# A change to a kernel

A Trainium2 kernel in Tile for eight cores. Each change is traced through the code before it is run; then its result is given, and at the end why.

## The inputs

From the reference program:

~~~python
D_MODEL = 1024
BATCH = 1
SEQ = 512
DEPTH = 2
N_A_LAYERS = DEPTH // 2
N_B_LAYERS = DEPTH - N_A_LAYERS
SSM_EXPAND = 2
SSM_D_INNER = SSM_EXPAND * D_MODEL
SSM_HEAD_DIM = 64
SSM_HEADS = SSM_D_INNER // SSM_HEAD_DIM
SSM_GROUPS = 4
SSM_HEADS_PER_GROUP = SSM_HEADS // SSM_GROUPS
SSM_STATE = 128
SSM_CONV = 4
SSM_CHUNK = 128
SSM_CONV_DIM = SSM_D_INNER + 2 * SSM_GROUPS * SSM_STATE
SSM_IN_DIM = 2 * SSM_D_INNER + 2 * SSM_GROUPS * SSM_STATE + SSM_HEADS
SB_HEADS = 16
SB_HEAD_DIM = 64
SB_WIDTH = SB_HEADS * SB_HEAD_DIM
SB_BLOCK = 128
D_FF = 2816
FFN_CONV = 3
PLE_DIM = 256
NORM_EPS = 1e-6
SSM_NORM_EPS = 1e-5
kernel_name = "yoco_mamba2_stickbreak_hybrid"
~~~

The reference program's inputs, by name, type and shape, before any split over the cores:

~~~text
x: bfloat16 [1, 512, 1024]
p: bfloat16 [2, 1, 512, 256]
attn_norm: bfloat16 [2, 1024]
ffn_norm: bfloat16 [2, 1024]
ple_norm: bfloat16 [2, 1024]
ssm_in_proj: bfloat16 [1, 1024, 5152]
ssm_conv_w: bfloat16 [1, 4, 3072]
ssm_conv_b: bfloat16 [1, 3072]
ssm_dt_bias: bfloat16 [1, 32]
ssm_a_log: bfloat16 [1, 32]
ssm_d: bfloat16 [1, 32]
ssm_norm: bfloat16 [1, 2048]
ssm_out_proj: bfloat16 [1, 2048, 1024]
kv_norm: bfloat16 [1024]
w_kv: bfloat16 [1024, 2048]
w_q: bfloat16 [1, 1024, 1024]
w_o: bfloat16 [1, 1024, 1024]
ffn_up: bfloat16 [2, 1024, 5632]
ffn_conv_w: bfloat16 [2, 3, 5632]
ffn_conv_b: bfloat16 [2, 5632]
ffn_down: bfloat16 [2, 2816, 1024]
ple_gate: bfloat16 [2, 1024, 1024]
ple_proj: bfloat16 [2, 256, 1024]
final_norm: bfloat16 [1024]
~~~

## The kernel

This version passes the check below. Parts that the changes do not touch are left out, as marked.

~~~python
import numpy as np
import ml_dtypes
import concourse.bass as bass
from concourse import mybir
ALL8 = ("core_a", "core_b", "hbm")
G = [list(range(8))]
BF = mybir.dt.bfloat16
FH = mybir.dt.float16
F32 = mybir.dt.float32
A = mybir.ActivationFunctionType
OP = mybir.AluOpType
NCH = 4
TT = 4 // NCH
T = 128 * TT
N = 16 * TT
LEADS = (0.0, 4.0, 8.0, 16.0)
FW = 1026
def input_shard_spec():
    return {
        "ssm_dt_bias": (None, ALL8),
        "ssm_a_log": (None, ALL8),
        "ssm_d": (None, ALL8),
        "ssm_norm": (None, ALL8),
        "ssm_out_proj": (None, ALL8, None),
        "w_q": (None, None, ALL8),
        "w_o": (None, ALL8, None),
        "ffn_down": (None, ALL8, None),
    }
def _consts():
    i = np.arange(128)
    p, f = i[:, None], i[None, :]
    cols = {
        "ident": (p == f),
        "tri_le": (p <= f),
        "tri_gt": (p > f),
        "mask": np.where(p <= f, -1e30, 0.0),
        "pair": (p % 16 == f % 16) & (p // 32 == f // 32),
        "sel": (p % 16 == np.arange(16)[None, :]),
    }
    off, parts, o = {}, [], 0
    for k, v in cols.items():
        v = np.asarray(v, dtype=np.float32)
        off[k] = (o, v.shape[1])
        o += v.shape[1]
        parts.append(v)
    return off, np.concatenate(parts, axis=1).astype(ml_dtypes.bfloat16)
class _Order:
    def __init__(self):
        self.nodes, self.acc, self.bufs, self.tag, self.ready, self.head, self.exp, self.tail, self.bonus = [], {}, {}, {}, {}, True, set(), {}, 0.0
    @staticmethod
    def box(ap):
        (ps, pn), *free = ap.ap
        size = {"float32": 4, "int32": 4}.get(str(ap.dtype).split(".")[-1], 2)
        p0, f0 = divmod(ap.offset, ps)
        lo = hi = f0
        for st, n in free:
            if st < 0:
                lo += st * (n - 1)
            else:
                hi += st * (n - 1)
        return p0, p0 + pn, lo * size, (hi + 1) * size
    def tile(self, pool, bufs, shape, dt, name, tag):
        t = pool.tile(shape, dt, name=name, tag=tag)
        nm = t[:].tensor.name
        self.tag[nm] = tag
        self.bufs[tag] = bufs
        return t
    def add(self, eng, fn, outs, ins, dur, lat=0.2, merge=False, queue=False, func=None):
        outs = [a for a in outs if a.tensor.name in self.tag]
        ins = [a for a in ins if a.tensor.name in self.tag]
        prev = self.nodes[-1] if self.nodes else None
        if merge and prev and prev["eng"] == eng and prev["out"] == outs[0].tensor.name and prev["dur"] + dur < 0.7:
            n = prev
            n["fns"].append(fn)
            n["dur"] += dur
        else:
            n = dict(i=len(self.nodes), eng=eng, fns=[fn], out=outs[0].tensor.name if outs else None, dur=dur, lat=lat, deps=set(), tiles=set(), bonus=self.bonus)
            self.nodes.append(n)
        i = n["i"]
        if queue and eng in self.tail:
            n["deps"].add(self.tail[eng])
        if queue:
            self.tail[eng] = i
        if func == "Exp":
            self.exp.add(i)
        if func == "Silu":
            n["deps"] |= self.exp
        for wr, aps in ((False, ins), (True, outs)):
            for a in aps:
                nm, b = a.tensor.name, self.box(a)
                n["tiles"].add(nm)
                ws, rs = self.acc.setdefault(nm, ([], []))
                for lst in ((ws, rs) if wr else (ws,)):
                    for j, q in lst:
                        if j != i and b[0] < q[1] and q[0] < b[1] and b[2] < q[3] and q[2] < b[3]:
                            n["deps"].add(j)
                (ws if wr else rs).append((i, b))
    def issue(self):
        N = self.nodes
# ... lines 100 to 127 left out
        def lag(a, b):
            if a["eng"] == b["eng"]:
                return {"pe": 0.0, "dve": 0.1, "dma": 0.0, "dmap": 0.0}.get(a["eng"], a["lat"])
            return a["lat"]
        lags = [[lag(n, N[u]) for u in users[n["i"]]] for n in N]
        back = [[(d, lag(N[d], n)) for d in n["deps"]] for n in N]
# ... lines 134 to 137 left out
        def forward(prio):
# ... lines 139 to 145 left out
            for n in N:
                if not wait[n["i"]]:
                    avail.setdefault(n["eng"], set()).add(n["i"])
            end_all = 0.0
            while len(out) < len(N):
# ... lines 151 to 195 left out
                for u, l in zip(users[i], lags[i]):
                    at[u] = max(at[u], end + l)
                    wait[u] -= 1
                    if not wait[u]:
                        avail.setdefault(N[u]["eng"], set()).add(u)
            return end_all, out, t_of
        def backward(t_of):
# ... lines 203 to 205 left out
            for n in N:
                if not wait[n["i"]]:
                    avail.setdefault(n["eng"], set()).add(n["i"])
            for _ in N:
# ... lines 210 to 221 left out
                for d, l in back[i]:
                    at[d] = max(at[d], end + l)
                    wait[d] -= 1
                    if not wait[d]:
                        avail.setdefault(N[d]["eng"], set()).add(d)
            return late
# ... lines 228 to 244 left out
class _Engine:
    def __init__(self, order, name, eng):
        self.order, self.name, self.eng = order, name, eng
    def __getattr__(self, op):
# ... lines 249 to 271 left out
def kernel(tc, ins, outs):
# ... lines 273 to 279 left out
    with tc.sbuf_pool(name="w", bufs=1) as W, tc.sbuf_pool(name="s", bufs=2) as S, tc.psum_pool(name="ps", bufs=8) as PS:
        order = _Order()
        pe, dve, act_, pool, sp = (_Engine(order, k, e) for k, e in
                                   (("pe", nc.tensor), ("dve", nc.vector), ("act", nc.scalar), ("pool", nc.gpsimd), ("sp", nc.sync)))
        def ps(shape, dt=F32):
            return order.tile(PS, 8, shape, dt, "ps", "ps")
        def wt(name, shape, dt=BF, tag=None):
            return order.tile(W, 1, shape, dt, name, tag or name)
        def stile(shape, dt, name, tag=None):
            return order.tile(S, 2, shape, dt, name, tag or name)
        def load(q, out, in_, lat=6.0):
            row = in_.shape[-1] * 2
            n = 2
            for k in out.shape:
                n *= k
            slow = q is nc.gpsimd
            dur = 0.53 if slow else max(0.3, n / 335e3 * (2 if row < 512 else 1))
            if order.head:
                q.dma_start(out=out, in_=in_)
                order.add("dmap" if slow else "dma", lambda: None, [out], [], dur, lat if slow else 1.5, queue=True)
            else:
                order.add("dma", lambda: q.dma_start(out=out, in_=in_), [out], [], dur, 2.0)
        def ld(out, in_):
            load(nc.sync, out, in_)
        def qa(out, in_):
            load(nc.scalar, out, in_)
        def qp(out, in_, lat=6.0):
            load(nc.gpsimd, out, in_, lat)
        xt = wt("xt", [128, 4, 1024])
        cst = wt("cst", [128, table.shape[1]])
        for t0, t1 in ((0, 1), (1, 2), (2, 4)):
            qa(out=xt[:, t0:t1, :], in_=ins["x"][0, t0 * 128:t1 * 128, :].rearrange("(t p) f -> p t f", p=128))
            if t1 == 1:
                qa(out=cst[:], in_=ctab[:, :])
        uni = wt("uni", [128, 2, 128])
        pool.memset(uni[:, 0], 1.0)
        pool.memset(uni[:, 1], 1.0 / 1024)
        def C(k):
            if k in ("ones", "mean"):
                return uni[:, 0 if k == "ones" else 1]
            o, w = off[k]
            return cst[:, o:o + w]
        prm = wt("prm", [66, 128])
        hv = wt("hv", [128, 16])
        cwr = wt("cwr", [5, 512])
        qa(out=prm[0:16, :], in_=ins["attn_norm"].rearrange("l (k p) -> (l k) p", p=128))
        qp(out=hv[:, 0:4], in_=ins["ssm_dt_bias"][0:1, :].to_broadcast([128, 4]))
        qp(out=hv[:, 4:8], in_=ins["ssm_a_log"][0:1, :].to_broadcast([128, 4]))
        ppid = nc.gpsimd.partition_id()
        pid_p, grp_p = nc.gpsimd.snap(ppid), nc.gpsimd.snap(ppid // 2)
        for r0, r1, src in ((0, 4, ins["ssm_conv_w"][0]), (4, 5, ins["ssm_conv_b"])):
            qp(out=cwr[r0:r1, 0:256], in_=src[:, bass.ds(pid_p * 256, 256)], lat=9.0)
            qp(out=cwr[r0:r1, 256:512].rearrange("k (b n) -> k b n", b=2),
               in_=src[:, 2048:3072].rearrange("k (b m) -> k b m", b=2)[:, :, bass.ds(grp_p * 128, 128)], lat=9.0)
        qp(out=hv[:, 8:12], in_=ins["ssm_d"][0:1, :].to_broadcast([128, 4]), lat=9.0)
        w_in = wt("w_in", [128, 8, 768])
        w_dt = wt("w_dt", [128, 8, 4])
# ... lines 337 to 341 left out
        ld(out=w_in[:, :, 512:768], in_=ipj[:, :, bass.ds(pid * 256, 256)])
        w_out = wt("w_out", [128, 2, 1024])
        ld(out=w_out[:], in_=ins["ssm_out_proj"][0].rearrange("(i p) c -> p i c", p=128))
        for nm, r in (("ffn_norm", 16), ("ple_norm", 32)):
# ... lines 346 to 349 left out
        xo, po = [], []
# ... lines 351 to 357 left out
        w_up, w_dn, w_pg, w_pp = [], [], [], []
        def gate(dst, after):
            src = after[0:1].rearrange("p a b c -> p (a b c)")[:, 0:1] if len(after.shape) == 4 else after[0:1].rearrange("p a b -> p (a b)")[:, 0:1]
            src = src.bitcast(BF)
            order.add("dma", lambda: nc.sync.dma_start(out=dst, in_=src), [dst], [src], 0.05, 2.0)
        def load_up(l, after=()):
            u = wt(f"w_up{l}", [128, 8, 704], tag=("w_up0", "w_in")[l])
            src = ins["ffn_up"][l].rearrange("(k p) c -> p k c", p=128)
            for k in range(0, 8, 4):
                for g in range(2):
                    if after:
                        gate(u[0:1, k, g * 352:g * 352 + 1], after[k // 2 + g])
                    ld(out=u[:, k:k + 4, g * 352:(g + 1) * 352], in_=src[:, k:k + 4, bass.ds(pid * 352 + g * 2816, 352)])
            w_up.append(u)
        def load_dn(l, after=()):
            d = wt(f"w_dn{l}", [128, 3, 1024], tag=("w_dn0", "w_qkv")[l])
            for j in range(3):
                n = 128 if j < 2 else 96
                if after:
                    gate(d[0:1, j, 0:1], after[j])
                ld(out=d[0:n, j, :], in_=ins["ffn_down"][l, j * 128:j * 128 + n, :])
            w_dn.append(d)
        def load_pg(l, after=()):
            g = wt(f"w_pg{l}", [128, 8, 1024], tag="w_pg")
            src = ins["ple_gate"][l].rearrange("(k p) c -> p k c", p=128)
            for k in range(0, 8, 2):
                if after:
                    gate(g[0:1, k, 0:1], after[k // 2])
                ld(out=g[:, k:k + 2, :], in_=src[:, k:k + 2, :])
            w_pg.append(g)
        def load_pp(l, after=()):
            pp = wt(f"w_pp{l}", [128, 2, 1024])
            if after:
                gate(pp[0:1, 0, 0:1], after[0])
            ld(out=pp[:], in_=ins["ple_proj"][l].rearrange("(k p) c -> p k c", p=128))
            w_pp.append(pp)
        load_up(0)
        load_dn(0)
        load_pg(0)
        load_pp(0)
        for c in range(NCH):
            p_ = wt(f"po{c}", [N, 2, 256])
            for l in range(2):
                ld(out=p_[:, l, :], in_=ins["p"][l, 0, c * T:(c + 1) * T, :].rearrange("(t m) f -> t m f", m=128)[:, bass.ds(pid * 16, 16), :])
            po.append(p_)
        w_qkv = wt("w_qkv", [128, 8, 384])
        def load_qkv(after):
            kvs = ins["w_kv"].rearrange("(k p) c -> p k c", p=128)
            for i, src in enumerate((ins["w_q"][0].rearrange("(k p) c -> p k c", p=128), kvs[:, :, bass.ds(pid * 128, 128)], kvs[:, :, bass.ds(pid * 128 + 1024, 128)])):
                gate(w_qkv[0:1, 0, i * 128:i * 128 + 1], after[i])
                ld(out=w_qkv[:, :, i * 128:(i + 1) * 128], in_=src)
        wqh = wt("wqh", [128, 8, 384], FH, tag="xt")
        w_o = wt("w_o", [128, 1024])
        order.head = False
        idh = wt("idh", [128, 128], FH)
        prmT = wt("prmT", [128, 66], F32)
        pg64 = wt("pg64", [128, 24], F32)
# ... lines 415 to 422 left out
        def params_a(n, skip=0):
            pt = ps([128, n], BF)
            pe.transpose(pt[:], prm[0:n, :], C("ident")[0:n, 0:n])
            if skip == 0:
                dve.tensor_scalar(prmT[:, 0:8], pt[:, 0:8], 1.0 / 16, None, OP.mult)
                skip = 8
            dve.tensor_copy(prmT[:, skip:n], pt[:, skip:n])
        def params_h():
            dve.tensor_copy(hvf[:, 0:8], hv[:, 0:8])
            act_.activation(aneg[:], hvf[:, 4:8], A.Exp)
            dve.tensor_scalar(aneg[:], aneg[:], -1.0, None, OP.mult)
# ... lines 434 to 439 left out
                pool.tensor_tensor(dgc[:, j], C("ident").unsqueeze(1).to_broadcast([128, 4, 128]), cwT[:, j, 0:4].unsqueeze(2).to_broadcast([128, 4, 128]), OP.mult)
            for j in (3, 1):
                for k in range(4):
                    dve.tensor_scalar(dgc[:, j, k], C("ident"), cwT[:, j, k:k + 1], None, OP.mult)
            for h in range(2):
                pool.tensor_copy(hvf[h * 64:(h + 1) * 64, 8:10], hv[h * 64:(h + 1) * 64, 8:12].rearrange("p (i h) -> p h i", h=2)[:, h, :])
            pool.tensor_tensor(dgD[:], C("ident").unsqueeze(1).to_broadcast([128, 2, 128]), hvf[:, 8:10].unsqueeze(2).to_broadcast([128, 2, 128]), OP.mult)
        def out_params():
            params_a(66, 16)
            pool.tensor_scalar(pg64[:, 0:16], prmT[:, 32:48], 1.0 / 64, None, OP.mult)
            pool.tensor_scalar(pg64[:, 16:24], prmT[:, 56:64], 1.0 / 64, None, OP.mult)
            for i in range(2):
                pool.tensor_scalar(w_outh[:, i, :], w_out[:, i, :], prmT[:, 64 + i:65 + i], None, OP.mult)
        def ffn_params():
            pt = ps([128, 2, 3, 8])
            for gv in range(2):
                for j in range(3):
                    n = 128 if j < 2 else 96
                    pe.matmul(pt[0:n, gv, j, :], fw[:, gv, j * 128:j * 128 + n], C("ident")[0:8, 0:8], start=True, stop=True)
            for p0, p1, j0, j1 in ((0, 128, 0, 2), (0, 96, 2, 3)):
                dve.tensor_copy(fwT[p0:p1, :, j0:j1], pt[p0:p1, :, j0:j1])
        def ffn_diag(l):
            d = wt(f"dgf{l}", [128, 6, 3, 128], tag=f"dg{l}")
            for gv in range(2):
                for j in range(3):
                    n = 128 if j < 2 else 96
                    pool.tensor_tensor(d[0:n, gv * 3 + j], C("ident")[0:n].unsqueeze(1).to_broadcast([n, 3, 128]),
                                            fwT[0:n, gv, j, l * 3:l * 3 + 3].unsqueeze(2).to_broadcast([n, 3, 128]), OP.mult)
            dgf.append(d)
        def qkv_params():
            for k in range(8):
                pool.tensor_scalar(wqh[:, k, 0:128], w_qkv[:, k, 0:128], prmT[:, 8 + k:9 + k], 0.125, OP.mult, OP.mult)
                pool.tensor_scalar(wqh[:, k, 128:384], w_qkv[:, k, 128:384], prmT[:, 48 + k:49 + k], None, OP.mult)
        def gain(r):
            return prmT[:, r:r + 8]
        I32 = mybir.dt.int32
        def rsqrt(x, shape, out_=None):
            g = stile(shape, F32, name="rq_g")
            e = stile(shape, F32, name="rq_e")
            y = out_ if out_ is not None else stile(shape, F32, name="rq_y")
            dve.tensor_scalar(g[:].bitcast(I32), x[:].bitcast(I32), -0.5, 1594952294.0, OP.mult, OP.add)
            if shape[1] == 1:
                dve.scalar_tensor_tensor(e[:], in0=g[:], scalar=x[:, 0:1], in1=g[:], op0=OP.mult, op1=OP.mult)
            else:
                dve.tensor_tensor(e[:], g[:], g[:], OP.mult)
                dve.tensor_tensor(e[:], e[:], x[:], OP.mult)
            dve.scalar_tensor_tensor(e[:], in0=e[:], scalar=-2.25332035, in1=e[:], op0=OP.add, op1=OP.mult)
            dve.scalar_tensor_tensor(y[:], in0=e[:], scalar=2.28252904, in1=g[:], op0=OP.add, op1=OP.mult)
            return y
        hx = [wt(f"hx{c}", [128, 8, T], FH, tag=f"agr_k{c}") for c in range(NCH)]
        rsb = [wt(f"rsb{c}", [128, T], FH) for c in range(NCH)]
        rs0 = [wt(f"rs0{c}", [128, TT], F32) for c in range(NCH)]
        def stage0(c):
            ss = stile([128, TT], F32, name="ss")
            for t in range(TT):
                xs = xt[:, c * TT + t, :]
                junk = order.tile(W, 1, [128, 1024], BF, "junk", f"dec{2 + t % 2}")
                if (c * TT + t) % 2 == 0:
                    act_.activation(junk[:], xs, A.Square, accum_out=ss[:, t:t + 1])
                else:
                    dve.scalar_tensor_tensor(junk[:], in0=xs, scalar=1.0, in1=xs, op0=OP.mult, op1=OP.mult, accum_out=ss[:, t:t + 1])
            if c == 0:
                params_a(16)
            for t in range(TT):
                for hf in range(2):
                    pt = ps([128, 4, 128])
                    for k in range(4):
                        pe.matmul(pt[:, k, :], xt[:, c * TT + t, (hf * 4 + k) * 128:(hf * 4 + k + 1) * 128], C("ident"), start=True, stop=True)
                    if hf == 0:
                        dve.tensor_tensor(hx[c][:, 0:4, t * 128:(t + 1) * 128], pt[:], gain(0)[:, 0:4].unsqueeze(2).to_broadcast([128, 4, 128]), OP.mult)
                    else:
                        for k in range(4):
                            act_.mul(hx[c][:, 4 + k, t * 128:(t + 1) * 128], pt[:, k, :], gain(4)[:, k:k + 1])
            dve.tensor_scalar(ss[:], ss[:], 1.0 / 1024 / 256, 1e-6 / 256, OP.mult, OP.add)
            rsqrt(ss, [128, TT], rs0[c])
            dg = stile([128, TT, 128], FH, name="dgx", tag="cd")
            for t in range(TT):
                dve.tensor_scalar(dg[:, t, :], C("ident"), rs0[c][:, t:t + 1], None, OP.mult)
            pr = ps([128, TT, 128])
            pe.matmul(pr[:], C("ones"), dg[:], start=True, stop=True)
            act_.copy(rsb[c][:].rearrange("p (t a) -> p t a", t=TT), pr[:])
# ... lines 521 to 590 left out
        rcv1 = [wt(f"rcv1{c}", [128, TT, FW], FH, tag=f"rcv_o{c}") for c in range(NCH)]
        def ssd(c, t):
# ... lines 593 to 608 left out
            M = stile([128, 4, 128], FH, name="M")
# ... lines 610 to 627 left out
            if not last:
# ... lines 629 to 633 left out
                dve.tensor_copy(stateb[:], state[:])
            g2 = stile([128, 2, 128], BF, name="g2")
            act_.activation(g2[:], g[:], A.Square)
            for hf in range(2):
                p = ps([128, 512])
                for i in range(2):
                    pe.matmul(p[:], g[:, i, :], w_outh[:, i, hf * 512:(hf + 1) * 512], start=(i == 0), stop=(i == 1))
                if hf == 0:
                    act_.copy(snd1[c][:, t, 0:512], p[:])
                else:
                    dve.tensor_copy(snd1[c][:, t, 512:1024], p[:])
            pq = ps([128, 2])
            for i in range(2):
                pe.matmul(pq[:, 0:1], g2[:, i, :], C("ones")[:, 0:1], start=(i == 0), stop=(i == 1))
            s2 = snd1[c][:, t, 1024:1026].bitcast(BF)
            dve.tensor_copy(s2[:, 0:1], pq[:, 0:1])
            dve.tensor_tensor(s2[:, 1:2], pq[:, 0:1], s2[:, 0:1], OP.subtract)
        def a2a(c, snd, rcv):
            def issue():
                with tc.collective(replica_groups=G, shared_outs=[rcv[:]], sems=1, stream=f"c{c}") as cc:
                    inc = cc.remote_dma_broadcast_einops(rcv[:].rearrange("p t f -> p (t f)"), snd[:].rearrange("p t f -> p (t f)"),
                                                         remote_sem=cc.sems[0], rearrange="R (S a) f -> S (R a) f")
                    cc.wait_inc(cc.sems[0], inc, acquire=[rcv[:]])
            order.add("x", issue, [rcv[:]], [snd[:]], 0.0057 * T, 0.75)
        def gather(c, snd, rcv):
            def issue():
                with tc.collective(replica_groups=G, shared_outs=[rcv], sems=1, stream=f"c{c}") as cc:
                    inc = cc.remote_dma_broadcast_einops(rcv, snd, remote_sem=cc.sems[0], repeat="R p f -> S p R f")
                    cc.wait_inc(cc.sems[0], inc, acquire=[rcv])
            order.add("x", issue, [rcv], [snd], 0.0057 * T, 0.75)
        h = [wt(f"h{c}", [128, 8, N], F32) for c in range(NCH)]
        def residual(c):
            xp = ps([128, 8, N])
            for k in range(8):
                pe.matmul(xp[:, k, :], xo[c][:, k * 128:(k + 1) * 128], C("ident")[0:N, 0:N], start=True, stop=True)
            act_.copy(h[c][:], xp[:])
        def fold(c, rcv, sel=None):
            hp = ps([128, 8, N])
            for k in range(8):
                for t in range(TT):
                    pe.matmul(hp[:, k, t * 16:(t + 1) * 16], rcv[:, t, k * 128:(k + 1) * 128], sel[:, t, :] if sel is not None else C("sel"), start=True, stop=True)
            dve.tensor_tensor(h[c][:], h[c][:], hp[:], OP.add)
        def fold1(c):
            pr = ps([128, TT])
            for i in range(2):
                pe.matmul(pr[:], C("pair"), rcv1[c][:, :, 1024 + i:1025 + i].bitcast(BF)[:, :, 0], start=(i == 0), stop=(i == 1))
            rs = stile([128, TT], F32, name="rs1")
            dve.tensor_scalar(rs[:], pr[:], 1.0 / 512, 1e-5, OP.mult, OP.add)
            rs = rsqrt(rs, [128, TT])
            sel = stile([128, TT, 16], FH, name="selr")
            for t in range(TT):
                dve.tensor_scalar(sel[:, t, :], C("sel"), rs[:, t:t + 1], None, OP.mult)
            fold(c, rcv1[c], sel)
        def sumsq(c):
            sq = stile([128, 8, N], BF, name="sq")
            act_.activation(sq[:], h[c][:], A.Square)
            return sq
        def rowscale(c, sq, scale=1.0):
            pr = ps([128, N])
            for k in range(8):
                pe.matmul(pr[:], C("mean"), sq[:, k, :], start=(k == 0), stop=(k == 7))
            rs = stile([128, N], F32, name="rs")
            dve.tensor_scalar(rs[:], pr[:], scale ** -2, 1e-6 * scale ** -2, OP.mult, OP.add)
            return rsqrt(rs, [128, N])
        agb = {}
        def norm_gather(c, nm, grow):
            snd = wt(f"ags_{nm}{c}", [128, 8, N], FH)
            rcv = wt(f"agr_{nm}{c}", [128, 8, 8, N], FH, tag=f"agr_{nm[0]}{c}")
            sq = sumsq(c)
            src = h[c]
            if grow is not None:
                src = stile([128, 8, N], F32, name="hg")
                pool.tensor_tensor(src[:], h[c][:], gain(grow).unsqueeze(2).to_broadcast([128, 8, N]), OP.mult)
            rs = rowscale(c, sq)
            dve.tensor_tensor(snd[:], src[:], rs[:].unsqueeze(1).to_broadcast([128, 8, N]), OP.mult)
            gather(c, snd[:].rearrange("p k n -> p (k n)"), rcv[:].rearrange("p r k n -> p r (k n)"))
            agb[nm, c] = rcv
        def mov(nm, c, k):
            return agb[nm, c][:, :, k, :].rearrange("p r (t a) -> p t r a", t=TT)
        uf = [[wt(f"uf{l}{c}", [128, 6, 2 + T], FH, tag=f"uf{c}") for c in range(NCH)] for l in range(2)]
        act = [[wt(f"act{l}{c}", [128, 3, T], FH, tag=f"act{c}") for c in range(NCH)] for l in range(2)]
        def ffn(l, c, nm):
            def up(j, gv):
                n = 128 if j < 2 else 96
                u = uf[l][c][0:n, gv * 3 + j, :]
                if c == 0:
                    pool.memset(u[:, 0:2], 0.0)
                else:
                    act_.copy(u[:, 0:2], uf[l][c - 1][0:n, gv * 3 + j, T:T + 2])
                p = ps([128, T])
                for k in range(8):
                    pe.matmul(p[0:n, :].rearrange("p (t r a) -> p t r a", t=TT, r=8), w_up[l][:, k, gv * 352 + j * 128:gv * 352 + j * 128 + n], mov(nm, c, k), start=(k == 0), stop=(k == 7))
                if gv == 0:
                    act_.copy(u[:, 2:], p[0:n, :])
                else:
                    dve.tensor_copy(u[:, 2:], p[0:n, :])
            def conv(j, gv):
                n = 128 if j < 2 else 96
                p = ps([128, T])
                for k in range(3):
                    pe.matmul(p[0:n, :], dgf[l][0:n, gv * 3 + j, k, 0:n], uf[l][c][0:n, gv * 3 + j, k:k + T], start=(k == 0), stop=(k == 2))
                return p
            def glu(j):
                n = 128 if j < 2 else 96
                pg = conv(j, 0)
                pv = conv(j, 1)
                sg = stile([128, T], FH, name="sg")
                act_.activation(sg[0:n], pg[0:n, :], A.Silu, bias=fwT[0:n, 0, j, 6 + l:7 + l])
                dve.scalar_tensor_tensor(act[l][c][0:n, j, :], in0=pv[0:n, :], scalar=fwT[0:n, 1, j, 6 + l:7 + l], in1=sg[0:n], op0=OP.add, op1=OP.mult)
            for j in range(3):
                for gv in range(2):
                    up(j, gv)
                if j:
                    glu(j - 1)
            glu(2)
        def proj_send(c, nm, parts):
            snd = wt(f"snd_{nm}{c}", [128, TT, 1024], FH, tag=f"snd{c}")
            rcv = wt(f"rcv_{nm}{c}", [128, TT, 1024], FH, tag=f"rcv_{nm[:2]}{c}")
            for t in range(TT):
                for hf in range(2):
                    p = ps([128, 512])
                    for i, (lhs, rhs) in enumerate(parts):
                        pe.matmul(p[:], lhs(t), rhs(hf), start=(i == 0), stop=(i == len(parts) - 1))
                    if hf == 0:
                        act_.copy(snd[:, t, 0:512], p[:])
                    else:
                        dve.tensor_copy(snd[:, t, 512:1024], p[:])
            a2a(c, snd, rcv)
            return rcv
        def ffn_down(l, c):
            parts = []
            for j in range(3):
                n = 128 if j < 2 else 96
                parts.append((lambda t, j=j, n=n: act[l][c][0:n, j, t * 128:(t + 1) * 128],
                              lambda hf, j=j, n=n: w_dn[l][0:n, j, hf * 512:(hf + 1) * 512]))
            return (proj_send(c, f"dn{l}", parts))
        pj = {}
        def ple_proj(l, c):
            pt = ps([128, 2, N], BF)
            for k in range(2):
                pe.transpose(pt[:, k, :], po[c][:, l, k * 128:(k + 1) * 128], C("ident")[0:N, 0:N])
            pT = stile([128, 2, N], FH, name="pT")
            act_.copy(pT[:], pt[:])
            pp = ps([128, 8, N])
            for j in range(8):
                for k in range(2):
                    pe.matmul(pp[:, j, :], w_pp[l][:, k, j * 128:(j + 1) * 128], pT[:, k, :], start=(k == 0), stop=(k == 1))
            r = wt(f"pj{l}{c}", [128, 8, N], FH)
            act_.mul(r[:], pp[:], 0.5)
            pj[l, c] = r
        def ple(l, c, rcv):
            fold(c, rcv)
            hn = stile([128, 8, N], FH, name="hn", tag="hn")
            dve.tensor_tensor(hn[:], h[c][:], pg64[:, 8 * l:8 * l + 8].unsqueeze(2).to_broadcast([128, 8, N]), OP.mult)
            sq = sumsq(c)
            hp = stile([128, 8, N], F32, name="hp")
            pool.tensor_tensor(hp[:], h[c][:], pj[l, c][:], OP.add)
            rs = rowscale(c, sq, 64.0)
            pg = ps([128, 8, N])
            for j in range(8):
                for k in range(8):
                    pe.matmul(pg[:, j, :], w_pg[l][:, k, j * 128:(j + 1) * 128], hn[:, k, :], start=(k == 0), stop=(k == 7))
            tg = stile([128, 8, N], F32, name="tg", tag="hg")
            dve.tensor_tensor(tg[:], pg[:], rs[:].unsqueeze(1).to_broadcast([128, 8, N]), OP.mult)
            th = stile([128, 8, N], FH, name="thp")
            act_.activation(th[:], tg[:], A.Tanh, scale=0.5)
            dve.tensor_tensor(th[:], th[:], pj[l, c][:], OP.mult)
            dve.tensor_tensor(h[c][:], hp[:], th[:], OP.add)
        qT = [wt(f"qT{c}", [128, T], FH) for c in range(NCH)]
        kT = wt("kT", [128, 512], FH)
        vv = wt("vv", [128, 4, 128], FH)
        oT = [wt(f"oT{c}", [128, T], FH) for c in range(NCH)]
        def qkv(c):
            vT = stile([128, T], FH, name="vT", tag="sg")
            for j, dst in ((0, qT[c][:]), (1, kT[:, c * T:(c + 1) * T]), (2, vT[:])):
                p = ps([128, T])
                for k in range(8):
                    pe.matmul(p[:].rearrange("p (t r a) -> p t r a", t=TT, r=8), wqh[:, k, j * 128:(j + 1) * 128], mov("kv", c, k), start=(k == 0), stop=(k == 7))
                act_.copy(dst, p[:])
            pv = ps([128, TT, 128], FH)
            for t in range(TT):
                pe.transpose(pv[:, t, :], vT[:, t * 128:(t + 1) * 128], idh[:])
            dve.tensor_copy(vv[:, c * TT:(c + 1) * TT, :], pv[:])
        def attn(c):
            units = [(t, q_) for t in range(TT) for q_ in range(2)]
            LL = {t: (c * TT + t + 1) * 128 for t in range(TT)}
            wvs = {}
            for u in units:
                t, q_ = u
                L, hs = LL[t], slice(q_ * 64, q_ * 64 + 64)
                pz = ps([128, 512])
                pe.matmul(pz[:, 0:L], qT[c][hs, t * 128:(t + 1) * 128], kT[hs, 0:L], start=True, stop=False)
                pe.matmul(pz[:, L - 128:L], C("ident"), C("mask"), start=False, stop=True)
                kp = order.tile(W, 1, [128, 512], F32, "kp", f"dec{units.index(u) % 2}")
                act_.activation(kp[:, 0:L], pz[:, 0:L], A.Tanh, scale=0.5)
                act_.activation(kp[:, 0:L], kp[:, 0:L], A.Copy, bias=0.5, scale=-0.5)
                P = order.tile(W, 1, [128, 513], F32, "P", f"dec{2 + units.index(u) % 2}")
                pool.memset(P[:, L:L + 1], 1.0)
                dve.tensor_tensor_scan(P[:, 0:L][:, ::-1], kp[:, 0:L][:, ::-1], kp[:, 0:L][:, ::-1], 1.0, OP.mult, OP.bypass)
                wv = order.tile(W, 1, [128, 512], FH, "wv", f"wv{units.index(u) % 4}")
                dve.tensor_tensor(wv[:, 0:L], P[:, 1:L + 1], P[:, 0:L], OP.subtract)
                wvs[u] = wv
            po_ = ps([128, T])
            for u in units:
                t, q_ = u
                nb, hs = LL[t] // 128, slice(q_ * 64, q_ * 64 + 64)
                pw = ps([128, 4, 128], FH)
                for b in range(nb):
                    pe.transpose(pw[:, b, :], wvs[u][:, b * 128:(b + 1) * 128], idh[:])
                wT = stile([128, 4, 128], FH, name="wT")
                act_.copy(wT[:, 0:nb], pw[:, 0:nb])
                for b in range(nb):
                    pe.matmul(po_[hs, t * 128:(t + 1) * 128], vv[:, b, hs], wT[:, b, :], start=(b == 0), stop=(b == nb - 1))
            dve.tensor_copy(oT[c][:], po_[:])
            return (proj_send(c, "o", [(lambda t: oT[c][:, t * 128:(t + 1) * 128], lambda hf: w_o[:, hf * 512:(hf + 1) * 512])]))
        every = wt("every", [128, 8, 1024], tag="w_up0")
        def final(c):
            hn = stile([128, 8, N], FH, name="hn", tag="hn")
            dve.tensor_tensor(hn[:], h[c][:], pg64[:, 16:24].unsqueeze(2).to_broadcast([128, 8, N]), OP.mult)
            sq = sumsq(c)
            pr = ps([N, 1])
            for k in range(8):
                pe.matmul(pr[:], sq[:, k, :], C("mean")[:, 0:1], start=(k == 0), stop=(k == 7))
            pts = [ps([N, 512], FH) for _ in range(2)]
            for k in range(8):
                pe.transpose(pts[k // 4][:, k % 4 * 128:(k % 4 + 1) * 128], hn[:, k, :], idh[:])
            rs = stile([N, 1], F32, name="rsf")
            dve.tensor_scalar(rs[:], pr[:], 1.0 / 4096, 1e-6 / 4096, OP.mult, OP.add)
            rs = rsqrt(rs, [N, 1])
            snd = wt(f"fs{c}", [N, 1024], BF, tag=f"xo{c}")
            rcv = every[32 * c:32 * c + N]
            act_.mul(snd[:, 0:512], pts[0][:], rs[:, 0:1])
            dve.tensor_scalar(snd[:, 512:1024], pts[1][:], rs[:, 0:1], None, OP.mult)
            gather(c, snd[:], rcv)
            for t in range(TT):
                tt = c * TT + t
                sp.dma_start(out=out[0, tt * 128:(tt + 1) * 128, :].rearrange("(r a) f -> a r f", r=8), in_=rcv[t * 16:(t + 1) * 16])
        R = range(NCH)
        def chunks():
            for c in R:
                order.bonus = float(NCH - 1 - c)
                yield c
            order.bonus = 0.0
        act_.copy(idh[:], C("ident"))
        for c in chunks():
            stage0(c)
        params_b()
        decay()
        out_params()
        for c in chunks():
            in_proj(c)
            for t in range(TT):
                ssd(c, t)
            a2a(c, snd1[c], rcv1[c])
        load_qkv([rcv1[i * NCH // 4] for i in range(3)])
        gate(w_o[0:1, 0:1], rcv1[NCH - 1])
        ld(out=w_o[:], in_=ins["w_o"][0])
        ffn_params()
        ffn_diag(0)
        ffn_diag(1)
        for c in chunks():
            ple_proj(0, c)
            residual(c)
            fold1(c)
            norm_gather(c, "f0", 16)
        qkv_params()
        load_pp(1, [agb["f0", 0]])
        load_up(1, [agb["f0", i * NCH // 4] for i in range(4)])
        r = {}
        for c in chunks():
            ffn(0, c, "f0")
            r[c] = ffn_down(0, c)
        load_dn(1, [r[(i + 1) * NCH // 4] for i in range(3)])
        for c in chunks():
            ple(0, c, r[c])
            norm_gather(c, "kv", None)
        for c in chunks():
            ple_proj(1, c)
            qkv(c)
            r[c] = attn(c)
        load_pg(1, [r[i * NCH // 4] for i in range(4)])
        for c in chunks():
            fold(c, r[c])
            norm_gather(c, "f1", 24)
        for c in chunks():
            ffn(1, c, "f1")
            r[c] = ffn_down(1, c)
        for c in chunks():
            ple(1, c, r[c])
            final(c)
        with tc.manual_schedule(engines={mybir.EngineType.PE, mybir.EngineType.Activation, mybir.EngineType.DVE}):
            order.issue()
~~~

## The check

Each version is built for the chip and then run in the instruction-level simulator with its race detector on. The run must end, and the outputs must be finite and agree with the reference within bounds. A version can fail by a data race, a semaphore race, a deadlock, NaN or inf, wrong values, a read of memory that it has not written, or a refusal by the build. The simulator fills memory that was never written with NaN and refuses most reads of bytes that still belong to an earlier tile. Tile gives a tile its slot at its first write; tiles of one tag take their slots in the order in which the code first writes them, while other ready work may be reordered; a deadlock over slots is found when the kernel is built.

## Change 1, to the kernel above

~~~diff
--- before.py
+++ after.py
@@ -13,6 +13,7 @@
 TT = 4 // NCH
 T = 128 * TT
 N = 16 * TT
+NG = NCH // 2
 LEADS = (0.0, 4.0, 8.0, 16.0)
 FW = 1026
 def input_shard_spec():
@@ -34,9 +35,12 @@
         "tri_le": (p <= f),
         "tri_gt": (p > f),
         "mask": np.where(p <= f, -1e30, 0.0),
-        "pair": (p % 16 == f % 16) & (p // 32 == f // 32),
+        "pair": ((p % 16 == f % 16) & (p // 32 == f // 32)) / 512,
         "sel": (p % 16 == np.arange(16)[None, :]),
     }
+    for k, eps in (("eps5", 1e-5), ("eps6", 1e-6), ("eps18", 1e-6 / 4096)):
+        hi = np.float32(eps).astype(ml_dtypes.bfloat16).astype(np.float32)
+        cols[k] = np.where(p == 0, hi, np.where(p == 1, np.float32(eps) - hi, 0))
     off, parts, o = {}, [], 0
     for k, v in cols.items():
         v = np.asarray(v, dtype=np.float32)
@@ -311,12 +315,13 @@
             qa(out=xt[:, t0:t1, :], in_=ins["x"][0, t0 * 128:t1 * 128, :].rearrange("(t p) f -> p t f", p=128))
             if t1 == 1:
                 qa(out=cst[:], in_=ctab[:, :])
-        uni = wt("uni", [128, 2, 128])
+        uni = wt("uni", [128, 3, 128])
         pool.memset(uni[:, 0], 1.0)
-        pool.memset(uni[:, 1], 1.0 / 1024)
+        pool.memset(uni[:, 1], 2.0 ** -10)
+        pool.memset(uni[:, 2], 2.0 ** -22)
         def C(k):
-            if k in ("ones", "mean"):
-                return uni[:, 0 if k == "ones" else 1]
+            if k in ("ones", "mean", "mean64"):
+                return uni[:, ("ones", "mean", "mean64").index(k)]
             o, w = off[k]
             return cst[:, o:o + w]
         prm = wt("prm", [66, 128])
@@ -478,7 +483,7 @@
             e = stile(shape, F32, name="rq_e")
             y = out_ if out_ is not None else stile(shape, F32, name="rq_y")
             dve.tensor_scalar(g[:].bitcast(I32), x[:].bitcast(I32), -0.5, 1594952294.0, OP.mult, OP.add)
-            if shape[1] == 1:
+            if list(shape[1:]) == [1]:
                 dve.scalar_tensor_tensor(e[:], in0=g[:], scalar=x[:, 0:1], in1=g[:], op0=OP.mult, op1=OP.mult)
             else:
                 dve.tensor_tensor(e[:], g[:], g[:], OP.mult)
@@ -486,7 +491,8 @@
             dve.scalar_tensor_tensor(e[:], in0=e[:], scalar=-2.25332035, in1=e[:], op0=OP.add, op1=OP.mult)
             dve.scalar_tensor_tensor(y[:], in0=e[:], scalar=2.28252904, in1=g[:], op0=OP.add, op1=OP.mult)
             return y
-        hx = [wt(f"hx{c}", [128, 8, T], FH, tag=f"agr_k{c}") for c in range(NCH)]
+        hxp = [wt(f"hx{g}", [128, 2, 8, T], FH, tag=f"agr_k{g}") for g in range(NG)]
+        hx = [hxp[c // 2][:, c % 2] for c in range(NCH)]
         rsb = [wt(f"rsb{c}", [128, T], FH) for c in range(NCH)]
         rs0 = [wt(f"rs0{c}", [128, TT], F32) for c in range(NCH)]
         def stage0(c):
@@ -655,59 +661,64 @@
                                                          remote_sem=cc.sems[0], rearrange="R (S a) f -> S (R a) f")
                     cc.wait_inc(cc.sems[0], inc, acquire=[rcv[:]])
             order.add("x", issue, [rcv[:]], [snd[:]], 0.0057 * T, 0.75)
-        def gather(c, snd, rcv):
+        def gather(c, snd, rcv, w=1):
             def issue():
                 with tc.collective(replica_groups=G, shared_outs=[rcv], sems=1, stream=f"c{c}") as cc:
                     inc = cc.remote_dma_broadcast_einops(rcv, snd, remote_sem=cc.sems[0], repeat="R p f -> S p R f")
                     cc.wait_inc(cc.sems[0], inc, acquire=[rcv])
-            order.add("x", issue, [rcv], [snd], 0.0057 * T, 0.75)
-        h = [wt(f"h{c}", [128, 8, N], F32) for c in range(NCH)]
+            order.add("x", issue, [rcv], [snd], 0.0057 * T * w, 0.75)
+        hq = [wt(f"h{g}", [128, 2, 8, N], F32) for g in range(NG)]
+        h = [hq[c // 2][:, c % 2] for c in range(NCH)]
         def residual(c):
             xp = ps([128, 8, N])
             for k in range(8):
                 pe.matmul(xp[:, k, :], xo[c][:, k * 128:(k + 1) * 128], C("ident")[0:N, 0:N], start=True, stop=True)
-            act_.copy(h[c][:], xp[:])
+            act_.copy(h[c], xp[:])
         def fold(c, rcv, sel=None):
             hp = ps([128, 8, N])
             for k in range(8):
                 for t in range(TT):
                     pe.matmul(hp[:, k, t * 16:(t + 1) * 16], rcv[:, t, k * 128:(k + 1) * 128], sel[:, t, :] if sel is not None else C("sel"), start=True, stop=True)
-            dve.tensor_tensor(h[c][:], h[c][:], hp[:], OP.add)
+            dve.tensor_tensor(h[c], h[c], hp[:], OP.add)
         def fold1(c):
             pr = ps([128, TT])
             for i in range(2):
-                pe.matmul(pr[:], C("pair"), rcv1[c][:, :, 1024 + i:1025 + i].bitcast(BF)[:, :, 0], start=(i == 0), stop=(i == 1))
-            rs = stile([128, TT], F32, name="rs1")
-            dve.tensor_scalar(rs[:], pr[:], 1.0 / 512, 1e-5, OP.mult, OP.add)
-            rs = rsqrt(rs, [128, TT])
+                pe.matmul(pr[:], C("pair"), rcv1[c][:, :, 1024 + i:1025 + i].bitcast(BF)[:, :, 0], start=(i == 0), stop=False)
+            pe.matmul(pr[:], C("ones"), C("eps5").to_broadcast([128, TT]), start=False, stop=True)
+            rs = rsqrt(pr, [128, TT])
             sel = stile([128, TT, 16], FH, name="selr")
             for t in range(TT):
                 dve.tensor_scalar(sel[:, t, :], C("sel"), rs[:, t:t + 1], None, OP.mult)
             fold(c, rcv1[c], sel)
-        def sumsq(c):
-            sq = stile([128, 8, N], BF, name="sq")
-            act_.activation(sq[:], h[c][:], A.Square)
+        def sumsq(h_):
+            sq = stile([128, h_.shape[1], 8, N], BF, name=f"sq{h_.shape[1]}")
+            act_.activation(sq[:], h_, A.Square)
             return sq
-        def rowscale(c, sq, scale=1.0):
-            pr = ps([128, N])
+        def rowscale(sq, w=1):
+            pr = ps([128, w, N])
             for k in range(8):
-                pe.matmul(pr[:], C("mean"), sq[:, k, :], start=(k == 0), stop=(k == 7))
-            rs = stile([128, N], F32, name="rs")
-            dve.tensor_scalar(rs[:], pr[:], scale ** -2, 1e-6 * scale ** -2, OP.mult, OP.add)
-            return rsqrt(rs, [128, N])
+                pe.matmul(pr[:], C("mean" if w == 1 else "mean64"), sq[:, :, k, :], start=(k == 0), stop=False)
+            pe.matmul(pr[:].rearrange("p c n -> p (c n)"), C("ones"), C("eps6" if w == 1 else "eps18").to_broadcast([128, w * N]), start=False, stop=True)
+            return rsqrt(pr, [128, w, N])
         agb = {}
         def norm_gather(c, nm, grow):
             snd = wt(f"ags_{nm}{c}", [128, 8, N], FH)
             rcv = wt(f"agr_{nm}{c}", [128, 8, 8, N], FH, tag=f"agr_{nm[0]}{c}")
-            sq = sumsq(c)
-            src = h[c]
-            if grow is not None:
-                src = stile([128, 8, N], F32, name="hg")
-                pool.tensor_tensor(src[:], h[c][:], gain(grow).unsqueeze(2).to_broadcast([128, 8, N]), OP.mult)
-            rs = rowscale(c, sq)
-            dve.tensor_tensor(snd[:], src[:], rs[:].unsqueeze(1).to_broadcast([128, 8, N]), OP.mult)
+            sq = sumsq(hq[c // 2][:, c % 2:c % 2 + 1])
+            src = stile([128, 8, N], F32, name="hg")
+            pool.tensor_tensor(src[:], h[c], gain(grow).unsqueeze(2).to_broadcast([128, 8, N]), OP.mult)
+            rs = rowscale(sq)
+            dve.tensor_tensor(snd[:], src[:], rs[:].to_broadcast([128, 8, N]), OP.mult)
             gather(c, snd[:].rearrange("p k n -> p (k n)"), rcv[:].rearrange("p r k n -> p r (k n)"))
             agb[nm, c] = rcv
+        def norm_gather2(g):
+            snd = wt(f"ags_kv{g}", [128, 2, 8, N], FH)
+            rcv = wt(f"agr_kv{g}", [128, 8, 16, N], FH, tag=f"agr_k{g}")
+            rs = rowscale(sumsq(hq[g][:]), 2)
+            dve.tensor_tensor(snd[:], hq[g][:], rs[:].unsqueeze(2).to_broadcast([128, 2, 8, N]), OP.mult)
+            gather(2 * g, snd[:].rearrange("p c k n -> p (c k n)"), rcv[:].rearrange("p r k n -> p r (k n)"), 2)
+            for i in range(2):
+                agb["kv", 2 * g + i] = rcv[:, :, 8 * i:8 * i + 8]
         def mov(nm, c, k):
             return agb[nm, c][:, :, k, :].rearrange("p r (t a) -> p t r a", t=TT)
         uf = [[wt(f"uf{l}{c}", [128, 6, 2 + T], FH, tag=f"uf{c}") for c in range(NCH)] for l in range(2)]
@@ -768,37 +779,42 @@
                               lambda hf, j=j, n=n: w_dn[l][0:n, j, hf * 512:(hf + 1) * 512]))
             return (proj_send(c, f"dn{l}", parts))
         pj = {}
-        def ple_proj(l, c):
-            pt = ps([128, 2, N], BF)
-            for k in range(2):
-                pe.transpose(pt[:, k, :], po[c][:, l, k * 128:(k + 1) * 128], C("ident")[0:N, 0:N])
-            pT = stile([128, 2, N], FH, name="pT")
+        def ple_proj(l, g):
+            pt = ps([128, 2, 2, N], BF)
+            for i in range(2):
+                for k in range(2):
+                    pe.transpose(pt[:, k, i, :], po[2 * g + i][:, l, k * 128:(k + 1) * 128], C("ident")[0:N, 0:N])
+            pT = stile([128, 2, 2, N], FH, name="pT")
             act_.copy(pT[:], pt[:])
-            pp = ps([128, 8, N])
+            pp = ps([128, 2, 8, N])
             for j in range(8):
                 for k in range(2):
-                    pe.matmul(pp[:, j, :], w_pp[l][:, k, j * 128:(j + 1) * 128], pT[:, k, :], start=(k == 0), stop=(k == 1))
-            r = wt(f"pj{l}{c}", [128, 8, N], FH)
+                    pe.matmul(pp[:, :, j, :], w_pp[l][:, k, j * 128:(j + 1) * 128], pT[:, k], start=(k == 0), stop=(k == 1))
+            r = wt(f"pj{l}{g}", [128, 2, 8, N], FH)
             act_.mul(r[:], pp[:], 0.5)
-            pj[l, c] = r
-        def ple(l, c, rcv):
-            fold(c, rcv)
-            hn = stile([128, 8, N], FH, name="hn", tag="hn")
-            dve.tensor_tensor(hn[:], h[c][:], pg64[:, 8 * l:8 * l + 8].unsqueeze(2).to_broadcast([128, 8, N]), OP.mult)
-            sq = sumsq(c)
-            hp = stile([128, 8, N], F32, name="hp")
-            pool.tensor_tensor(hp[:], h[c][:], pj[l, c][:], OP.add)
-            rs = rowscale(c, sq, 64.0)
-            pg = ps([128, 8, N])
+            pj[l, g] = r
+        def gain64(r):
+            return pg64[:, r:r + 8].unsqueeze(1).unsqueeze(3).to_broadcast([128, 2, 8, N])
+        def ple(l, g, rcvs):
+            for i in range(2):
+                fold(2 * g + i, rcvs[2 * g + i])
+            sh = [128, 2, 8, N]
+            hn = stile(sh, FH, name="hn", tag="hn")
+            dve.tensor_tensor(hn[:], hq[g][:], gain64(8 * l), OP.mult)
+            sq = sumsq(hq[g][:])
+            hp = stile(sh, F32, name="hp")
+            pool.tensor_tensor(hp[:], hq[g][:], pj[l, g][:], OP.add)
+            rs = rowscale(sq, 2)
+            pg = ps(sh)
             for j in range(8):
                 for k in range(8):
-                    pe.matmul(pg[:, j, :], w_pg[l][:, k, j * 128:(j + 1) * 128], hn[:, k, :], start=(k == 0), stop=(k == 7))
-            tg = stile([128, 8, N], F32, name="tg", tag="hg")
-            dve.tensor_tensor(tg[:], pg[:], rs[:].unsqueeze(1).to_broadcast([128, 8, N]), OP.mult)
-            th = stile([128, 8, N], FH, name="thp")
+                    pe.matmul(pg[:, :, j, :], w_pg[l][:, k, j * 128:(j + 1) * 128], hn[:, :, k, :], start=(k == 0), stop=(k == 7))
+            tg = stile(sh, F32, name="tg", tag="tg")
+            dve.tensor_tensor(tg[:], pg[:], rs[:].unsqueeze(2).to_broadcast(sh), OP.mult)
+            th = stile(sh, FH, name="thp")
             act_.activation(th[:], tg[:], A.Tanh, scale=0.5)
-            dve.tensor_tensor(th[:], th[:], pj[l, c][:], OP.mult)
-            dve.tensor_tensor(h[c][:], hp[:], th[:], OP.add)
+            dve.tensor_tensor(th[:], th[:], pj[l, g][:], OP.mult)
+            dve.tensor_tensor(hq[g][:], hp[:], th[:], OP.add)
         qT = [wt(f"qT{c}", [128, T], FH) for c in range(NCH)]
         kT = wt("kT", [128, 512], FH)
         vv = wt("vv", [128, 4, 128], FH)
@@ -847,32 +863,37 @@
             dve.tensor_copy(oT[c][:], po_[:])
             return (proj_send(c, "o", [(lambda t: oT[c][:, t * 128:(t + 1) * 128], lambda hf: w_o[:, hf * 512:(hf + 1) * 512])]))
         every = wt("every", [128, 8, 1024], tag="w_up0")
-        def final(c):
-            hn = stile([128, 8, N], FH, name="hn", tag="hn")
-            dve.tensor_tensor(hn[:], h[c][:], pg64[:, 16:24].unsqueeze(2).to_broadcast([128, 8, N]), OP.mult)
-            sq = sumsq(c)
-            pr = ps([N, 1])
+        def final(g):
+            sh = [128, 2, 8, N]
+            hn = stile(sh, FH, name="hn", tag="hn")
+            dve.tensor_tensor(hn[:], hq[g][:], gain64(16), OP.mult)
+            sq = sumsq(hq[g][:])
+            pr = ps([2 * N, 1])
             for k in range(8):
-                pe.matmul(pr[:], sq[:, k, :], C("mean")[:, 0:1], start=(k == 0), stop=(k == 7))
-            pts = [ps([N, 512], FH) for _ in range(2)]
+                pe.matmul(pr[:], sq[:, :, k, :], C("mean64")[:, 0:1], start=(k == 0), stop=False)
+            pe.matmul(pr[:], C("ones")[:, 0:2 * N], C("eps18"), start=False, stop=True)
+            pts = [ps([2 * N, 512], FH) for _ in range(2)]
             for k in range(8):
-                pe.transpose(pts[k // 4][:, k % 4 * 128:(k % 4 + 1) * 128], hn[:, k, :], idh[:])
-            rs = stile([N, 1], F32, name="rsf")
-            dve.tensor_scalar(rs[:], pr[:], 1.0 / 4096, 1e-6 / 4096, OP.mult, OP.add)
-            rs = rsqrt(rs, [N, 1])
-            snd = wt(f"fs{c}", [N, 1024], BF, tag=f"xo{c}")
-            rcv = every[32 * c:32 * c + N]
+                pe.transpose(pts[k // 4][:, k % 4 * 128:(k % 4 + 1) * 128], hn[:, :, k, :], idh[:])
+            rs = rsqrt(pr, [2 * N, 1])
+            snd = wt(f"fs{g}", [2 * N, 1024], BF, tag=f"xo{2 * g}")
+            rcv = every[32 * g:32 * g + 2 * N]
             act_.mul(snd[:, 0:512], pts[0][:], rs[:, 0:1])
             dve.tensor_scalar(snd[:, 512:1024], pts[1][:], rs[:, 0:1], None, OP.mult)
-            gather(c, snd[:], rcv)
-            for t in range(TT):
-                tt = c * TT + t
-                sp.dma_start(out=out[0, tt * 128:(tt + 1) * 128, :].rearrange("(r a) f -> a r f", r=8), in_=rcv[t * 16:(t + 1) * 16])
+            gather(2 * g, snd[:], rcv, 2)
+            for i in range(2):
+                tt = 2 * g + i
+                sp.dma_start(out=out[0, tt * 128:(tt + 1) * 128, :].rearrange("(r a) f -> a r f", r=8), in_=rcv[i * 16:(i + 1) * 16])
         R = range(NCH)
         def chunks():
             for c in R:
                 order.bonus = float(NCH - 1 - c)
                 yield c
+            order.bonus = 0.0
+        def pairs():
+            for g in range(NG):
+                order.bonus = float(NCH - 2 - 2 * g)
+                yield g
             order.bonus = 0.0
         act_.copy(idh[:], C("ident"))
         for c in chunks():
@@ -891,8 +912,9 @@
         ffn_params()
         ffn_diag(0)
         ffn_diag(1)
+        for g in pairs():
+            ple_proj(0, g)
         for c in chunks():
-            ple_proj(0, c)
             residual(c)
             fold1(c)
             norm_gather(c, "f0", 16)
@@ -904,11 +926,12 @@
             ffn(0, c, "f0")
             r[c] = ffn_down(0, c)
         load_dn(1, [r[(i + 1) * NCH // 4] for i in range(3)])
+        for g in pairs():
+            ple(0, g, r)
+            norm_gather2(g)
+        for g in pairs():
+            ple_proj(1, g)
         for c in chunks():
-            ple(0, c, r[c])
-            norm_gather(c, "kv", None)
-        for c in chunks():
-            ple_proj(1, c)
             qkv(c)
             r[c] = attn(c)
         load_pg(1, [r[i * NCH // 4] for i in range(4)])
@@ -918,8 +941,8 @@
         for c in chunks():
             ffn(1, c, "f1")
             r[c] = ffn_down(1, c)
-        for c in chunks():
-            ple(1, c, r[c])
-            final(c)
+        for g in pairs():
+            ple(1, g, r)
+            final(g)
         with tc.manual_schedule(engines={mybir.EngineType.PE, mybir.EngineType.Activation, mybir.EngineType.DVE}):
             order.issue()
~~~

### Trace

1. The hunks, in order.
- `NG = NCH // 2` is 2. NCH=4, TT=1, T=128 and N=16 stay.
- `_consts`: `pair` is divided by 512; columns `eps5`, `eps6`, `eps18`, each [128,1], are added to `cst`.
- `uni` grows to three planes: 1, 2^-10 and 2^-22; `C("mean64")` names the third.
- `rsqrt`: the test becomes `list(shape[1:]) == [1]`.
- `hx` becomes views of `hxp[g]` [128,2,8,128], tags `agr_k0` and `agr_k1`.
- `gather` takes a cost weight `w`; `h` becomes views of `hq[g]` [128,2,8,16].
- `fold1` and `rowscale` add epsilon by a matmul and hand PSUM to `rsqrt`; `sumsq` takes an AP.
- `norm_gather` always applies a gain; `norm_gather2(g)` is new and gathers two chunks for "kv".
- `ple_proj`, `ple` and `final` work on pairs; `tg` gets its own tag.
- The driver uses `pairs()`, calls `norm_gather2` for kv, and moves the `ple_proj` calls.

2. Epsilon columns. Does `ones.T @ eps5` give 1e-5? `p` is [128,1]. Row 0 holds the bf16 rounding of eps, row 1 the remainder, and the rest is 0. Summing over 128 partitions gives hi+lo in every output row. The remainder is rounded to bf16 again, which is harmless. The bytes come from `qa(out=cst[:], in_=ctab[:, :])`, and the tile's width follows `table.shape[1]`, 656+3 = 659. A bf16 operand at any even byte is element-aligned. Closed.

3. `fold1`. Was 1/512 counted once? Before, `dve.tensor_scalar(rs[:], pr[:], 1.0 / 512, 1e-5, ...)`; now 1/512 sits in `pair`, exact as 2^-9, and that multiply is gone. Flags: i=0 start, i=1 neither, the epsilon matmul `stop=True`. All three write the same [128,1] columns, so epsilon accumulates where the bits are set. The value agrees with the old one.

4. PSUM into `rsqrt`. Is each operand legal for VectorE? For [128,1]: `g` reads `x` as int32 from PSUM, one tensor input; then `in0=g`, `in1=g` are SBUF and `scalar=x[:, 0:1]` is a pointer scalar in PSUM. The Trainium skill allows one PSUM tensor input per VectorE instruction and says pointer scalars do not count. For [128,1,16], `shape[1:]` is [1,16], so the else branch runs: `tensor_tensor(e, e, x)` has one PSUM input. The changed test is what keeps [128,1,16] out of the scalar branch. Legal both ways.

5. `rowscale` with w=1. `sq[:, :, k, :]` is [128,1,16], as is `pr`. Eight matmuls with 2^-10 and then `eps6` give mean+1e-6. `rs[:].to_broadcast([128, 8, N])` widens the size-1 dim. This matches the old scale=1 result for f0 and f1, both of which pass a gain row (16, 24), so dropping the `None` branch there loses nothing.

6. `rowscale` with w=2. It selects `mean64` and `eps18`. 2^-22 = 2^-10 / 4096, and epsilon is 1e-6/4096. So `rsqrt` yields 64·rsqrt(mean+1e-6). The old code reached this with `scale ** -2` at scale 64. Who calls it with w=2? `ple` does, through `rowscale(sq, 2)`, and `norm_gather2` does, through `rowscale(sumsq(hq[g][:]), 2)`.

7. `ple`: is 64 compensated? `hn` uses `gain64(8 * l)`, from `pg64`, made by `pool.tensor_scalar(pg64[:, 0:16], prmT[:, 32:48], 1.0 / 64, ...)`. 1/64 times 64 is 1. `final` uses `pg64[:, 16:24]` with `mean64`/`eps18`, as the old 1/4096 did. Both balance.

8. `norm_gather2`: is 64 compensated there? The send buffer is `dve.tensor_tensor(snd[:], hq[g][:], rs[:].unsqueeze(2)..., OP.mult)`, so `snd` = 64·h/rms, with no 1/64. The old call was `norm_gather(c, "kv", None)`, which used `rowscale(c, sq)` at scale 1 and sent h/rms. Could the weights absorb it? The consumer multiplies `mov("kv", c, k)` by `wqh`, and `qkv_params` is unchanged: `prmT[:, 8 + k:9 + k], 0.125` for q, `prmT[:, 48 + k:49 + k], None` for k and v. Rows 8–15 and 48–55 of `prmT` are plain copies in `params_a`; only rows 0–7 are scaled, by 1/16 for stage 0. The copies of the three projection results out of PSUM in `qkv` are plain `act_.copy(dst, p[:])`. Nothing printed divides by 64.

9. What follows, for chunk 0: q, k and v are each 64 times too large. `pz` is q·k, so 4096 times too large. `A.Tanh` with scale=0.5 turns this into a near step, and `kp` = 0.5-0.5·tanh sits almost at 0 or 1. The stick-breaking weights `wv` become nearly one-hot. v adds another factor 64, so `snd_o` is about 64 times an ordinary output, and `fold(c, r[c])` adds it to `h`. Chunk 3 reads the same `wqh` and a gather with the same factor, so every chunk is affected. A later norm cannot undo it, because the residual stream and the attention output are mixed before it.

10. Would this overflow instead? `snd` is fp16: normalised entries of a few units times 64 are a few hundred, below 65504. v, `oT` and `snd_o` keep one factor of 64 each. `pz` is fp32, and saturated tanh is finite; the mask's -1e30 gives kp=1. No NaN or inf is evident; unusually large drawn weights would be needed.

11. Layout of the kv gather. `snd` flattens (c,k,n) to 256 elements; `rcv` [128,8,16,16] has k index 8c+k. `rcv[:, :, 8 * i:8 * i + 8]` picks chunk 2g+i. Bytes are 8·16·16·2 = 4096, equal to `hxp[g]`, 2·8·128·2 = 4096, so tag `agr_k{g}` does not grow. Indices hold.

12. `ple_proj`. `pt[:, k, i, :]` takes po of chunk 2g+i; `pT[:, k]` is [128,2,16] and `pp[:, :, j, :]` matches. Each j finishes both k before the next `start`, and clearing bits leaves finished data alone. `pp` and `pg` take 1024 bytes, inside one bank. All of `pj[l, g]` is written before `ple` reads it.

13. `final`. `pr` [32,1] has rows ordered (chunk, token), as do the transposed `hn[:, :, k, :]` and `rcv = every[32 * g:32 * g + 2 * N]`; `rcv[i * 16:(i + 1) * 16]` goes to block 2g+i. The two groups use partitions 0–31 and 32–63. The two-level stationary pattern has 32 columns; steps inside a partition are legal.

14. Left-out lines: `in_proj` reads `hx[c]`, now an AP; `__getattr__` records operands. Neither is decided here, and neither can alter the scale in step 8.

15. Forecast: the build and run should reach the end. The certain fault, on every schedule, is the uncompensated 64 in `norm_gather2`, met when `qkv` consumes it. Expected outcome: finite outputs that miss the reference. Overflow to inf or a builder's objection to the new two-level stationary operands is possible but less likely.

Verdict before the run: it gives wrong values (chance of passing: 4 in 100).

### Result

The version was refused by the build.

~~~text
AssertionError: matmul: the stationary operand (lhsT) lowers to [[256, 128], [128, 2], [1, 16]], which must be a [K, M] pattern with exactly one free dimension (got 3 dims including the partition dim); slice or rearrange lhsT so its free dims merge (the compiler back end: "RHS AP can only have one free dimension")
~~~

## Trying a fix

The whole message concerns one `lhsT`. In `final`, `sq[:, :, k, :]` of a [128, 2, 8, 16] tile has partition step 256 over 128 rows, chunk step 8·16 = 128 over 2, and token step 1 over 16. These free dims cannot merge, contrary to step 13. Making `final` work on pairs set this off, and `hn[:, :, k, :]` in its transposes has the same pattern. Storing k outside the chunk makes 32 contiguous columns per k: `sumsq` does so for every user, and `final` does so for its own `hn`. In `ple` and `rowscale` these operands are moving, where two free dims serve. The factor 64 of step 8 is a second fault; `rowscale` needs a scale separate from its width, which avoids shrinking the fp16 weights `wqh`.

~~~diff
--- before.py
+++ after.py
@@ -692,12 +692,12 @@
             fold(c, rcv1[c], sel)
         def sumsq(h_):
-            sq = stile([128, h_.shape[1], 8, N], BF, name=f"sq{h_.shape[1]}")
-            act_.activation(sq[:], h_, A.Square)
+            sq = stile([128, 8, h_.shape[1], N], BF, name=f"sq{h_.shape[1]}")
+            act_.activation(sq[:].rearrange("p k c n -> p c k n"), h_, A.Square)
             return sq
-        def rowscale(sq, w=1):
+        def rowscale(sq, w=1, scale=1):
             pr = ps([128, w, N])
             for k in range(8):
-                pe.matmul(pr[:], C("mean" if w == 1 else "mean64"), sq[:, :, k, :], start=(k == 0), stop=False)
-            pe.matmul(pr[:].rearrange("p c n -> p (c n)"), C("ones"), C("eps6" if w == 1 else "eps18").to_broadcast([128, w * N]), start=False, stop=True)
+                pe.matmul(pr[:], C("mean" if scale == 1 else "mean64"), sq[:, k], start=(k == 0), stop=False)
+            pe.matmul(pr[:].rearrange("p c n -> p (c n)"), C("ones"), C("eps6" if scale == 1 else "eps18").to_broadcast([128, w * N]), start=False, stop=True)
             return rsqrt(pr, [128, w, N])
         agb = {}
@@ -805,5 +805,5 @@
             hp = stile(sh, F32, name="hp")
             pool.tensor_tensor(hp[:], hq[g][:], pj[l, g][:], OP.add)
-            rs = rowscale(sq, 2)
+            rs = rowscale(sq, 2, 64)
             pg = ps(sh)
             for j in range(8):
@@ -866,14 +866,14 @@
         def final(g):
             sh = [128, 2, 8, N]
-            hn = stile(sh, FH, name="hn", tag="hn")
-            dve.tensor_tensor(hn[:], hq[g][:], gain64(16), OP.mult)
+            hn = stile([128, 8, 2, N], FH, name="hn", tag="hn")
+            dve.tensor_tensor(hn[:].rearrange("p k c n -> p c k n"), hq[g][:], gain64(16), OP.mult)
             sq = sumsq(hq[g][:])
             pr = ps([2 * N, 1])
             for k in range(8):
-                pe.matmul(pr[:], sq[:, :, k, :], C("mean64")[:, 0:1], start=(k == 0), stop=False)
+                pe.matmul(pr[:], sq[:, k].rearrange("p c n -> p (c n)"), C("mean64")[:, 0:1], start=(k == 0), stop=False)
             pe.matmul(pr[:], C("ones")[:, 0:2 * N], C("eps18"), start=False, stop=True)
             pts = [ps([2 * N, 512], FH) for _ in range(2)]
             for k in range(8):
-                pe.transpose(pts[k // 4][:, k % 4 * 128:(k % 4 + 1) * 128], hn[:, :, k, :], idh[:])
+                pe.transpose(pts[k // 4][:, k % 4 * 128:(k % 4 + 1) * 128], hn[:, k].rearrange("p c n -> p (c n)"), idh[:])
             rs = rsqrt(pr, [2 * N, 1])
             snd = wt(f"fs{g}", [2 * N, 1024], BF, tag=f"xo{2 * g}")
~~~

Both stationary operands in `final` become one run of 32 columns, in the same chunk and token order as before. `norm_gather2` sends unscaled normalised rows, while `ple` keeps 64 against its 1/64. The tiles keep their byte counts. The new risks are the three-level output patterns on ScalarE and VectorE. The first refusal may still hide an SBUF total or an objection in left-out code, but a pass is the likelier outcome. Chance of passing: 80 in 100.

The patched version was refused by the build.

~~~text
ValueError: Not enough space for pool "s" with 24.875 kb per partition, max_allocated=0 in MemoryType.SB. There was 23.375 kb per partition left
Pool allocated at kernel.py:284
~~~

### A second try, on top of the first

The stationary refusal is gone; an allocation fault behind it now shows. The message puts pool "s" at 24.875 kb per partition and the space left at 23.375, so 1.5 kb must go. The pool has `bufs=2`. Change 1 gave `tg` its own tag, while `hg` keeps 2·512 bytes under another: sharing again saves 1 kb. It also named the squares `sq1` and `sq2`; one tag saves the 2·256 bytes of the smaller, 0.5 kb. Both splits are lines of the change, and both cost space for tiles that shared a tag before it. Together they give exactly 1.5 kb, an exact fit by the printed figures. For margin `wT` takes the tag of `M`: both are [128, 4, 128] fp16, one used in `ssd`, the other in the later `attn`, which saves 2·1024 bytes.

~~~diff
--- before.py
+++ after.py
@@ -692,5 +692,5 @@
             fold(c, rcv1[c], sel)
         def sumsq(h_):
-            sq = stile([128, 8, h_.shape[1], N], BF, name=f"sq{h_.shape[1]}")
+            sq = stile([128, 8, h_.shape[1], N], BF, name=f"sq{h_.shape[1]}", tag="sq")
             act_.activation(sq[:].rearrange("p k c n -> p c k n"), h_, A.Square)
             return sq
@@ -810,5 +810,5 @@
                 for k in range(8):
                     pe.matmul(pg[:, :, j, :], w_pg[l][:, k, j * 128:(j + 1) * 128], hn[:, :, k, :], start=(k == 0), stop=(k == 7))
-            tg = stile(sh, F32, name="tg", tag="tg")
+            tg = stile(sh, F32, name="tg", tag="hg")
             dve.tensor_tensor(tg[:], pg[:], rs[:].unsqueeze(2).to_broadcast(sh), OP.mult)
             th = stile(sh, FH, name="thp")
@@ -857,5 +857,5 @@
                 for b in range(nb):
                     pe.transpose(pw[:, b, :], wvs[u][:, b * 128:(b + 1) * 128], idh[:])
-                wT = stile([128, 4, 128], FH, name="wT")
+                wT = stile([128, 4, 128], FH, name="wT", tag="M")
                 act_.copy(wT[:, 0:nb], pw[:, 0:nb])
                 for b in range(nb):
~~~

The pool falls by 3.5 kb to 21.375, below the 23.375 left. The first two shared tags return to the order of the passing kernel, where `hg` and `tg` took turns, and `M` is finished with before `attn` needs `wT`. A slot deadlock is therefore unlikely. What remains open is whatever the allocation hid: an unseen use in left-out lines, the merged gathers, or a bound missed by the numbers. Chance of passing: 82 in 100.

The patched version passed the check.

The run confirms that the stationary operands build, that pool "s" fits and that the values agree; the patched version was not run on a chip. The patch cures both refusals and keeps the pairing. It gives up the separate slots of `tg` and `hg`, and makes `wT` take turns with `M`. No run tested the `M` tag or the scale hunk alone, so neither the need for that tag nor the effect of the factor 64 is proven.

## Why change 1 failed

The build decides the first case: a stationary operand may have exactly one free dimension, as its message states. Before the change, `final(c)` handled one chunk and `sq[:, k, :]` had a single free dim of 16.

The second rule is about space. A tag takes its largest tile times `bufs`, so two tiles on one tag cost the larger, and on two tags the sum. Before the change one tag held every `sq`, and `tg` used the tag of `hg`.

The trace in hindsight. Step 13 went wrong. It met `hn[:, :, k, :]`, an operand with the refused pattern, called it a "two-level stationary pattern" with 32 columns, and closed it with "steps inside a partition are legal". That fact about partitions says nothing of how many free dims a stationary operand may have. The legality was assumed. The steps of the slice, which show that the dims do not merge, could be written out before any run.

Step 15 named a builder's objection to these operands but ranked it below the numeric fault, and its claim that build and run "should reach the end" was false. The verdict of wrong values was therefore false too: the version was refused before it could run.

The trace also added up no space for pool "s". Step 1 noted that `tg` "gets its own tag", and step 11 checked only `agr_k{g}`. The left-out tiles keep the total out of reach, but the printed lines show that the doubled tiles and the split tags make the pool larger.

The factor of 64 in steps 8 and 9 follows from the printed lines, but no version that has it was ever run. The patched version does not have it: `rowscale(sq, w=1, scale=1)` picks `mean` and `eps6` for `norm_gather2`, and `ple` alone asks for the scale with `rowscale(sq, 2, 64)`.

To carry over. When a change batches chunks by adding a leading free dim, write out the [step, count] list of every matmul and transpose stationary operand and check that its free dims merge into one. Do this apart from the moving operands, which may be sliced the same way. Then add up the bytes of each tag that grew or was split, times its `bufs`.
